# A change to a kernel

A Trainium2 kernel in raw Bass. Each change is traced through the code before it is run; then its result is given, and at the end why.

## The inputs

From the reference program:

~~~python
D_MODEL = 2048
BATCH = 1
SEQ = 256
DEPTH = 1
EPS = 1e-6
BLOCK_Q = 128
CONV_WIDTH = D_MODEL // 2
CONV_GROUPS = 8
CONV_TAPS = 3
FOX_HEAD_DIM = 128
FOX_HEADS = (D_MODEL // 2) // FOX_HEAD_DIM
FOX_WIDTH = FOX_HEADS * FOX_HEAD_DIM
MEM_TOKENS = 256
MEM_HEADS = 4
MEM_HEAD_DIM = (D_MODEL // 2) // MEM_HEADS
MEM_WIDTH = MEM_HEADS * MEM_HEAD_DIM
N_BRANCHES = 3
D_FF = 4 * D_MODEL
IN_COLS = 3 * CONV_WIDTH + 3 * FOX_WIDTH + FOX_HEADS + MEM_WIDTH + N_BRANCHES * D_MODEL
kernel_name = "hybrid_gated_conv_fox_memxattn_block"
_drawn_inputs = setup_inputs
def setup_inputs(seed: int = 0) -> dict:
    key = jax.random.key(seed)
    ks = jax.random.split(key, 20)
    f32 = jnp.float32
    def nrm(k, shape, fan_in):
        return jax.random.normal(k, shape, f32) * (fan_in ** -0.5)
    def gain(k, n):
        return 1.0 + 0.02 * jax.random.normal(k, (n,), f32)
    return {
        "x": jax.random.normal(ks[0], (BATCH, SEQ, D_MODEL), f32),
        "mem": jax.random.normal(ks[1], (BATCH, MEM_TOKENS, D_MODEL), f32),
        "norm1_g": gain(ks[2], D_MODEL),
        "w_in": nrm(ks[3], (D_MODEL, IN_COLS), D_MODEL),
        "b_f": jax.random.uniform(ks[4], (FOX_HEADS,), f32, minval=1.0, maxval=4.0),
        "conv_w": nrm(ks[5], (CONV_TAPS, CONV_WIDTH), CONV_TAPS),
        "fox_q_g": gain(ks[6], FOX_HEAD_DIM),
        "fox_k_g": gain(ks[7], FOX_HEAD_DIM),
        "mem_norm_g": gain(ks[8], D_MODEL),
        "w_mem_kv": nrm(ks[9], (D_MODEL, 2 * MEM_WIDTH), D_MODEL),
        "mem_q_g": gain(ks[10], MEM_HEAD_DIM),
        "mem_k_g": gain(ks[11], MEM_HEAD_DIM),
        "w_conv_out": nrm(ks[12], (CONV_WIDTH, D_MODEL), CONV_WIDTH),
        "w_fox_out": nrm(ks[13], (FOX_WIDTH, D_MODEL), FOX_WIDTH),
        "w_mem_out": nrm(ks[14], (MEM_WIDTH, D_MODEL), MEM_WIDTH),
        "w_out": nrm(ks[15], (D_MODEL, D_MODEL), D_MODEL),
        "norm2_g": gain(ks[16], D_MODEL),
        "w_up": nrm(ks[17], (D_MODEL, D_FF), D_MODEL),
        "w_down": nrm(ks[18], (D_FF, D_MODEL), D_FF),
    }
def setup_inputs(seed=0):
    import zlib
    import numpy as np
    out = dict(_drawn_inputs(seed))
    spreads = {}
    factors = {'norm1_g': 2.925,
     'fox_q_g': 27.696,
     'fox_k_g': 32.698,
     'mem_norm_g': 8.0,
     'mem_q_g': 8.0,
     'mem_k_g': 8.0,
     'norm2_g': 13.016}
    for name, (base, spread) in spreads.items():
        noise = np.random.default_rng([zlib.crc32(name.encode()), seed]).standard_normal(out[name].shape)
        drawn = base * np.exp(spread * noise) if base else spread * noise
        out[name] = __import__('jax').numpy.asarray(drawn.astype(out[name].dtype))
    for name, factor in factors.items():
        out[name] = (out[name] * factor).astype(out[name].dtype)
    return out
~~~

## The kernel

This version passes the check below. Parts that the changes do not touch are left out, as marked.

~~~python
from contextlib import ExitStack
import concourse.bass as bass
from concourse import mybir
F32 = mybir.dt.float32
F32R = mybir.dt.float32r
BF16 = mybir.dt.bfloat16
ALU = mybir.AluOpType
ACT = mybir.ActivationFunctionType
AX_X = mybir.AxisListType.X
P = 128
D = 2048
TOK = 2
# ... lines 13 to 16 left out
FH, MH = 8, 4
# ... lines 18 to 24 left out
RING = 4
# ... lines 26 to 28 left out
C_MQ = C_F + FH
C_GATE = C_MQ + CW
NBC = CW // COLS
NBD = D // COLS
B_KV = 0
B_MQ = B_KV + NBD
# ... lines 35 to 40 left out
B_GATE = B_CB + NBC
B_PROJ = B_GATE + 3 * NBD
B_WO = B_PROJ + 3 * NBD
B_FF = B_WO + NBD
QUARTERS = D_FF // D
B_END = B_FF + 2 * NBD * QUARTERS
def first(b):
    if b <= B_PROJ:
        return PPB * b
    if b <= B_WO:
        return PPB * B_PROJ + HALF * (b - B_PROJ)
    return PPB * B_PROJ + HALF * (B_WO - B_PROJ) + PPB * (b - B_WO)
def end(b):
    return first(b + 1) - 1
def block_of(n):
    return max(b for b in range(B_END) if first(b) <= n)
def by_dve(b):
    return b >= B_PROJ or B_CV <= b < B_CB
def banks_of(b):
    at = 4 if b in (B_KV + 2, B_WO + NBD - 1) else 2 * (b % 2)
    return [at, at + 1]
def emptied(b):
    return sum(by_dve(c) == by_dve(b) for c in range(b + 1))
G_MK = 0
G_MQ = G_MK + MH
G_FQ = G_MQ + MH
G_FK = G_FQ + FH // 2
G_CONV = G_FK + FH // 2
G_MERGED = G_CONV + CW // P
# ... lines 70 to 80 stand in the diff
CONV_SLOT = first(B_GATE)
STRAIGHT = 2
CONV_STEP = 2
def merged_end(j):
    return end(B_PROJ + 3 * j + 2)
def taken_at(b):
    return 18 + b if b < 2 else end(b) + 3
K_ORDER = ((0, 1, 2, 4, 3, 5, 6, 7),) * 3 + ((0, 1, 3, 2, 4, 7, 5, 6),)
FAST_AT = ((4, 7), (4, 7), (4, 7), (2, 5))
FAST_K = (3, 7)
FASTS = sum(len(at) for at in FAST_AT)
GROUPS = KT // PK
WIDE = 2 * COLS
FF_BLOCKS = 2 * D // WIDE
UPS = D // WIDE
FF_PIECES = FF_BLOCKS * 2 * GROUPS
C22, C12, C21, C11, P5, P6, P7, P1 = range(8)
S_1, S_2, S_3, S_4 = range(4)
T_1, T_3, T_2, T_4 = range(4)
PLAIN_PIECES = FF_PIECES - 2 * FASTS
GATE_FAST = (2, 5)
GATE_BLOCKS = (B_PROJ - B_GATE - STRAIGHT) // 2
def gate_piece(jb, at=0):
    return first(B_GATE + STRAIGHT) + 2 * (GROUPS * jb + at)
def gate_index(jb, at):
    return len(GATE_FAST) * jb + GATE_FAST.index(at)
def ff_piece(q, blk=0, at=0):
    return first(B_FF) + FF_PIECES * q + 2 * (GROUPS * blk + at)
def ff_place(n):
    q, m = divmod(n - first(B_FF), FF_PIECES)
    blk, m = divmod(m, 2 * GROUPS)
    return q, blk, m // 2, m % 2
def is_fast(n):
    if n < first(B_FF):
        return False
    _, blk, at, _ = ff_place(n)
    return at in FAST_AT[blk]
def plain(n):
    return n - sum(is_fast(m) for m in range(first(B_FF), n))
def fast_index(q, blk, at):
    return FASTS * q + sum(len(f) for f in FAST_AT[:blk]) + FAST_AT[blk].index(at)
def last_fast(q, blk):
    return fast_index(q, blk, FAST_AT[blk][-1])
def freed_by(n):
    if is_fast(n):
        return max((m for m in range(first(B_FF), n - n % 2) if is_fast(m)), default=-1)
    return max(m for m in range(n) if not is_fast(m) and plain(m) == plain(n) - RING)
def load_order(q):
    return sorted(range(ff_piece(q), ff_piece(q + 1)), key=lambda n: (freed_by(n), n))
R_N1, R_NM, R_N2, R_CW = 0, KT, 2 * KT, 3 * KT
R_FQ = R_CW + 3 * (CW // P)
R_FK = R_FQ + 1
R_MQ = R_FK + 1
R_MK = R_MQ + 2
R_WF = R_MK + 2
# ... lines 136 to 143 stand in the diff
MEM_SPANS = ((0, 256), (256, 512))
FOX_SPANS = ((0, P), (P, 3 * P))
def hi_groups(g):
    return max(0, g - G_MERGED)
class Steps:
    def __init__(self, dve, sem):
        self.dve, self.sem, self.n = dve, sem, 0
    def __call__(self, ins):
        self.n += 1
        ins.then_inc(self.sem, 1)
        self.dve.wait_ge(self.sem, self.n)
def build(nc, t, out):
    ctx = ExitStack()
    with ctx:
        def sb(name, shape, dt):
            return ctx.enter_context(nc.sbuf_tensor(name, shape, dt))
        def two_views(name_a, shape_a, dt_a, name_b, shape_b, dt_b):
            with ExitStack() as once:
                a = once.enter_context(nc.sbuf_tensor(name_a, shape_a, dt_a))
            return a, sb(name_b, shape_b, dt_b)
        def sem(name):
            return ctx.enter_context(nc.semaphore(name))
        raw_all = sb("raw", [P, RING, PK * COLS], F32)
        whi_all = sb("whi", [P, RING, PK * COLS], F32R)
        wlo_all = sb("wlo", [P, RING, PK * COLS], F32R)
        raw, whi, wlo = [[w[:, i, :].rearrange("p (k n) -> p k n", k=PK) for i in range(RING)]
                         for w in (raw_all, whi_all, wlo_all)]
# ... lines 171 to 209 left out
        sel, junk = two_views("sel", [P, FH, P], F32R, "junk", [P, TOK * COLS], F32)
# ... lines 211 to 222 left out
        q_sb = pool_f[:, 0:2048]
        k_sb = pool_f[:, 2048:4096]
        v_sb = pool_f[:, 4096:6144].rearrange("p (t n) -> p t n", t=TOK)
        mq_sb = pool_f[:, 6144:8192]
        mk_sb = pool_f[:, 8192:10240]
# ... lines 228 to 236 left out
        f_rows, f_sum = prob[:, 0:TOK * P], prob[:, TOK * P:TOK * P + FH]
# ... lines 238 to 251 left out
        bank_all = ctx.enter_context(nc.psum_tensor("bank", [P, 8, 512], F32))
        bank = [bank_all[:, i, :] for i in range(8)]
# ... lines 254 to 260 left out
        act_emptied, dve_emptied = sem("act_emptied"), sem("dve_emptied")
# ... lines 262 to 268 left out
        decay_made, decay_hi, decay_ready = sem("decay_made"), sem("decay_hi"), sem("decay_ready")
        tr_made, tr_hi, tr_taken = sem("tr_made"), sem("tr_hi"), sem("tr_taken")
        squares, var_ready, root_ready = sem("squares"), sem("var_ready"), sem("root_ready")
        mem_scaled, x_scaled = sem("mem_scaled"), sem("x_scaled")
        normed = sem("normed")
# ... lines 274 to 322 left out
        def source(b):
# ... lines 324 to 328 left out
            if b < B_WO:
                j, branch = divmod(b - B_PROJ, 3)
                return w_branch[branch][:, :, COLS * j:COLS * (j + 1)]
            j = b - B_WO
# ... lines 333 to 335 left out
        def _(sp):
# ... lines 337 to 342 left out
            def load_block(b):
                for k in range(0, KT if not B_PROJ <= b < B_WO else CW // P, PK):
# ... lines 345 to 397 left out
            def load_ff(n, src, base=0):
# ... lines 399 to 406 left out
                slot = plain(n) % RING
                sp.dma_start(raw[slot], src).then_inc(landed[slot], 16)
# ... lines 409 to 439 left out
        def _(pool):
# ... lines 441 to 452 left out
            pool.wait_ge(normed, 4)
            row = [ident[:, at:at + FH].unsqueeze(2).to_broadcast([P, FH, P]) for at in (0, 32)]
            pool.tensor_tensor(sel[:], row[0], row[1], ALU.add).then_inc(sel_ready, 1)
        @block.scalar
        def _(act):
            def split(n, base=0, base16=0):
                slot = plain(n) % RING
                act.wait_ge(landed[slot], base16 + 16 * (plain(n) // RING + 1))
                if n >= RING:
                    act.wait_ge(piece_used, base + (n - RING + 1))
                act.activation(whi[n % RING], raw[slot], ACT.Copy).then_inc(hi_ready, 1)
            def empty(b, outs, scale, func=ACT.Copy, base=0):
                act.wait_ge(piece_used, base + (max(end(b) + 1, KT)))
# ... lines 466 to 470 left out
                last.then_inc(act_emptied, 1)
            def by_head(region, c):
                v = region.rearrange("p (c t n) -> p c t n", t=TOK, n=P)
                return [v[:, 4 * c:4 * c + 4, tok, :] for tok in range(TOK)]
            def by_token(region, c):
                return [region[:, tok, COLS * c:COLS * (c + 1)] for tok in range(TOK)]
# ... lines 477 to 512 left out
            def conv_events(n):
                for c in range(CW // P):
                    s = CONV_SLOT + CONV_STEP * c
                    if n == s + 3:
                        g = G_CONV + c
                        act.wait_ge(tr_made, g + 1)
                        act.wait_ge(tr_taken, g)
                        act.activation(u_pad[:, 2:2 + TOK * P], bank[tr_bank(g)][:, 0:TOK * P],
                                       ACT.Copy).then_inc(pad_ready, 1)
                    if n == s + 4:
                        act.wait_ge(tr_taken, G_CONV + c + 1)
                        act.activation(y_parts[:, 0, c, :], y_sb, ACT.Copy).then_inc(y_hi, 1)
            for n in range(first(B_GATE + STRAIGHT)):
# ... lines 526 to 563 left out
                if n == 24:
                    v = wf_parts[:, 0:WF_WIDE * KT].rearrange("p (k a n) -> p a k n", a=2, n=FH)
                    act.activation(v[:, 0], wf_raw.rearrange("p (k n) -> p k n", n=FH),
# ... lines 567 to 577 left out
                    act.wait_ge(decay_made, 1)
                    act.activation(decay[:], o_bank[:, 0:TOK * P], ACT.Copy).then_inc(decay_hi, 1)
                for b in range(max(0, block_of(n) - 2), block_of(n) + 1):
                    if n != taken_at(b) or by_dve(b):
                        continue
                    if b == B_KV:
                        act.wait_ge(mem_scaled, 1)
                    if b == B_MQ:
                        act.wait_ge(x_scaled, 1)
                    if b < B_KV + NBC:
                        empty(b, by_head(mk_sb, b), r_mem)
                    elif b < B_MQ:
                        empty(b, by_token(mv_sb, b - NBC), r_mem)
                    elif b < B_FQ:
                        empty(b, by_head(mq_sb, b - B_MQ), r_x)
                    elif b < B_FK:
                        empty(b, by_head(q_sb, b - B_FQ), r_x)
                    elif b < B_FV:
                        empty(b, by_head(k_sb, b - B_FK), r_x)
                    elif b < B_CC:
                        empty(b, by_token(v_sb, b - B_FV), r_x)
                    elif b < B_CV:
                        empty(b, by_head(conv_u, b - B_CC), r_x)
                    elif b < B_GATE:
                        empty(b, by_head(conv_b, b - B_CB), r_x)
                    else:
                        if b == B_GATE:
# ... lines 605 to 614 stand in the diff
                for side in sides:
                    split(gate_piece(jb, at) + side)
                    conv_events(gate_piece(jb, at) + side)
            def gate_sums_hi(jb, at):
                f, n = gate_index(jb, at), gate_piece(jb, at)
                if f:
                    before = gate_piece(*((jb, GATE_FAST[0]) if at == GATE_FAST[1] else (jb - 1, GATE_FAST[1])))
                    act.wait_ge(piece_used, before + 2)
                for h in range(2):
                    act.wait_ge(gt_made, 3 * f + 1 + 2 * h)
                    act.activation(gt_hi[:, 2 * h:2 * h + 2, :], gt_raw[h], ACT.Copy).then_inc(gt_hi_ready, 1)
                for u in range(2):
                    act.wait_ge(landed[(n + u) % RING], 16 * ((n + u) // RING + 1))
                act.wait_ge(piece_used, n + 2 - RING)
                r = n % RING
                src, dst = [w[:, r:r + 2, :].rearrange("p r n -> p (r n)")[:, COLS:] for w in (raw_all, whi_all)]
                act.activation(dst, src, ACT.Copy).then_inc(hi_ready, 2)
            def sigmoids(jb, side):
                act.wait_ge(gate_summed, 2 * jb + side + 1)
                v = gate_half(jb, side)
                for tok in range(TOK):
                    last = act.activation(v[:, tok, :], v[:, tok, :], ACT.Sigmoid, scale=r_x[:, tok:tok + 1])
                last.then_inc(gate_ready, 1)
            for jb in range(GATE_BLOCKS):
                gate_upper(0, jb)
                gate_upper(1, jb, (0,))
                if jb == 0:
# ... lines 642 to 684 left out
            def wo_events(n):
                for j in range(NBD):
                    e = end(B_WO + j)
                    if n == e + 4:
                        act.wait_ge(dve_emptied, emptied(B_WO + j))
# ... lines 690 to 695 left out
                    for a in range(2):
                        if n == e + 6 + a:
                            g, pair = G_X2 + 2 * j + a, 2 * j + a
# ... lines 699 to 704 left out
                if n == end(B_WO + FAST_K[0] // 2) + 10:
                    s_hi(0, 0, s_up)
                if n == end(B_WO + NBD - 1) + 5:
                    square_root(6, 2)
            for n in range(first(B_PROJ), first(B_FF)):
# ... lines 710 to 713 left out
                for j in range(NBD):
                    for a in range(2):
                        if n == merged_end(j) + 6 + a:
                            plain_hi(G_MERGED + 2 * j + a, 4 * j + 2 * a, lhs_a)
                wo_events(n)
            def quarter(q, i):
# ... lines 720 to 757 left out
                def relu_square(blk, side):
                    at = FF_BLOCKS * q + blk - 1
                    z, count = halves[side], 2 * (UPS * q + blk - 1) + side + 1
# ... lines 761 to 766 left out
                    act.wait_ge(relu_ready, by_8 + TOK * count)
# ... lines 768 to 853 left out
        def _(dve):
# ... lines 855 to 859 left out
            def operand_lo(g, dst, k, gain):
# ... lines 861 to 866 left out
                last.then_inc(tr_taken, 1)
# ... lines 868 to 881 left out
            def plain_lo(g, k, dst, base=0, bk=None):
                dve.wait_ge(tr_hi, base + (hi_groups(g) + 1))
                dve.tensor_tensor(dst[:, 1, k:k + PK, :],
                                  bank[tr_bank(g) if bk is None else bk].rearrange("p (c n) -> p c n", c=PK),
                                  dst[:, 0, k:k + PK, :].bitcast(F32),
                                  ALU.subtract).then_inc(tr_taken, 1)
# ... lines 888 to 903 left out
            def head_squares(b, region, c, dst):
                dve.wait_ge(act_emptied, emptied(b))
                part = region[:, 1024 * c:1024 * (c + 1)]
                step(dve.tensor_tensor(junk[:], part, part, ALU.mult))
                step(dve.tensor_reduce(dst, junk[:].rearrange("p (c n) -> p c n", n=P), AX_X, ALU.add))
            def scale_heads(region, r, halves):
                v = region.rearrange("p (h a t n) -> p a t h n", a=halves, t=TOK, n=P)
# ... lines 911 to 916 left out
                last.then_inc(normed, 1)
            def head_taken(g, region, at, gains):
                dve.wait_ge(tr_made, g + 1)
                w = 512 // len(gains)
                for j, gain in enumerate(gains):
                    last = dve.tensor_scalar(region[:, 512 * at + w * j:512 * at + w * (j + 1)],
                                             bank[tr_bank(g)][:, w * j:w * (j + 1)], gain, None,
                                             ALU.mult)
                last.then_inc(tr_taken, 1)
            def conv_events(n):
                if n == CONV_SLOT + 2:
                    step(dve.memset(u_pad[:, 0:2], 0.0))
                for c in range(CW // P):
                    s = CONV_SLOT + CONV_STEP * c
                    if n == s + 3:
                        g = G_CONV + c
# ... lines 933 to 939 left out
                        dve.tensor_tensor(y_sb, tap_sum, bank[tr_bank(g)][:, 256:512],
                                          ALU.mult).then_inc(tr_taken, 1)
# ... lines 942 to 947 left out
            for n in range(first(B_GATE + STRAIGHT)):
# ... lines 949 to 970 left out
                if n in (19, 22):
                    c = (n - 19) // 3
                    head_squares(c, mk_sb, c, ss_k8[:, 8 * c:8 * c + 8])
                if n in (45, 51):
                    c = (n - 45) // 6
                    head_squares(B_MQ + c, mq_sb, c, ss_q8[:, 8 * c:8 * c + 8])
                if n in (60, 67):
                    c = (n - 60) // 7
                    head_squares(B_FQ + c, q_sb, c, ss_fq[:, 8 * c:8 * c + 8])
                if n in (76, 83):
                    c = (n - 76) // 7
                    head_squares(B_FK + c, k_sb, c, ss_fk[:, 8 * c:8 * c + 8])
                if n in (22, 52):
                    ss8, ss = (ss_k8, ss_mk) if n == 22 else (ss_q8, ss_mq)
                    pair = ss8.rearrange("p (h a t) -> p a h t", a=2, t=TOK)
                    step(dve.tensor_tensor(ss.rearrange("p (h t) -> p h t", t=TOK), pair[:, 0],
                                           pair[:, 1], ALU.add))
                    variance(ss, 8, 2 * P)
                if n == 68:
                    variance(ss_fq, 16, P)
                if n == 84:
                    variance(ss_fk, 16, P)
                if n == 24:
                    inverse_root(1, 8, ss_mk)
                if n == 54:
                    inverse_root(3, 8, ss_mq)
                if n == 70:
                    inverse_root(4, 16, ss_fq)
                if n == 86:
                    inverse_root(5, 16, ss_fk)
                if n == 25:
                    scale_heads(mk_sb, ss_mk, 2)
                if n == 55:
                    scale_heads(mq_sb, ss_mq, 2)
                if n == 72:
                    scale_heads(q_sb, ss_fq, 1)
                if n == 88:
                    scale_heads(k_sb, ss_fk, 1)
                j = n - X_AT
# ... lines 1010 to 1016 stand in the diff
                    if n == FQ_SLOT + 3 + j:
                        head_taken(G_FQ + j, q_sb, j, [q_gain[:, 0:1]])
                    if n == FK_SLOT + 3 + j:
                        head_taken(G_FK + j, k_sb, j, [col[:, R_FK:R_FK + 1]])
                for u in range(len(GATE_FAST)):
                    if n == 34 + 6 * u:
                        a21, a11, a22, a12 = [ga_raw[:, c, :] for c in range(4)]
                        s1, s2, s3, s4 = [gs_raw[:, c, :] for c in range(4)]
                        dve.wait_ge(ga_copied, u + 1)
                        dve.tensor_tensor(s1, a21, a22, ALU.add).then_inc(gs_made, 1)
                        dve.tensor_tensor(s3, a11, a21, ALU.subtract).then_inc(gs_made, 1)
                        dve.wait_ge(gs_made, 4 * u + 1)
                        dve.tensor_tensor(s2, s1, a11, ALU.subtract).then_inc(gs_made, 1)
                        dve.wait_ge(gs_made, 4 * u + 3)
                        dve.tensor_tensor(s4, a12, s2, ALU.subtract).then_inc(gs_made, 1)
                    if n == 37 + 6 * u:
                        dve.wait_ge(gs_hi_ready, u + 1)
                        dve.tensor_tensor(gs_parts[:, 1, u], gs_raw[:], gs_parts[:, 0, u].bitcast(F32),
                                          ALU.subtract).then_inc(gs_lo_ready, 1)
                if n == 26:
                    dve.wait_ge(wf_hi, 1)
                    v = wf_parts[:, 0:WF_WIDE * KT].rearrange("p (k a n) -> p a k n", a=2, n=FH)
                    dve.memset(wf_parts[:, WF_WIDE * KT:].bitcast(F32), 0.0)
                    step(dve.tensor_tensor(f_sum[0:WF_WIDE, :], ident[0:WF_WIDE, 0:FH],
                                           ident[0:WF_WIDE, FH:2 * FH], ALU.add))
                    dve.tensor_tensor(v[:, 1], wf_raw.rearrange("p (k n) -> p k n", n=FH),
                                      v[:, 0].bitcast(F32), ALU.subtract).then_inc(wf_lo, 1)
# ... lines 1044 to 1047 left out
                if n == F_SLOT + 7:
                    dve.wait_ge(f_summed, 1)
                    for tok in range(TOK):
                        s = slice(FH * tok, FH * (tok + 1))
                        step(dve.scalar_tensor_tensor(z_exp[:, s],
                                                      o_bank[:, 256 + s.start:256 + s.stop], r_x[:, tok:tok + 1],
                                                      b_f, ALU.mult, ALU.add))
                    step(dve.tensor_scalar(z_neg, z_exp, -1.0, None, ALU.mult))
                    dve.tensor_tensor(z_abs, z_exp, z_neg, ALU.max).then_inc(abs_ready, 1)
                if n == F_SLOT + 8:
                    dve.wait_ge(exp_ready, 1)
                    dve.tensor_scalar(z_exp, z_exp, 1.0, None, ALU.add).then_inc(one_more, 1)
                if n == F_SLOT + 9:
                    step(dve.memset(nlf_cols, 0.0))
                    dve.wait_ge(log_ready, 1)
                    a, c = [v.rearrange("p (t h) -> p t h", t=TOK) for v in (z_neg, z_abs)]
                    for at in (0, 32):
                        dve.scalar_tensor_tensor(nlf_cols[:, :, at:at + FH], a, 0.0, c, ALU.max,
                                                 ALU.add).then_inc(nlf_ready, 1)
                if n == F_SLOT + 15:
                    dve.wait_ge(decay_hi, 1)
                    dve.tensor_tensor(decay[32:64, :], o_bank[32:64, 0:TOK * P],
                                      decay[32:64, :].bitcast(F32), ALU.subtract).then_inc(decay_ready, 1)
                for b in (B_CV, B_CV + 1):
                    if n == taken_at(b):
                        dve.wait_ge(piece_used, end(b) + 1)
                        dve.wait_ge(act_emptied, emptied(B_CV - 1))
                        v = conv_u.rearrange("p (c t n) -> p c t n", t=TOK, n=P)
                        for tok in range(TOK):
                            u = v[:, 4 * (b - B_CV):4 * (b - B_CV) + 4, tok, :]
                            last = dve.scalar_tensor_tensor(
                                u, bank[banks_of(b)[tok]].rearrange("p (c n) -> p c n", n=P),
# ... lines 1080 to 1105 stand in the diff
                                          o_bank[:, 0:256 * m].rearrange("p (c n) -> p c n", c=m),
                                          lhs_b[:, 0, c:c + m, :].bitcast(F32),
                                          ALU.subtract).then_inc(pv_taken, 1)
                conv_events(n)
            def gate_lower(at, jb, sides=(0, 1)):
                for side in sides:
                    split(gate_piece(jb, at) + side)
                    conv_events(gate_piece(jb, at) + side)
            def gate_sums(jb, at):
                f, n = gate_index(jb, at), gate_piece(jb, at)
                for u in range(2):
                    dve.wait_ge(landed[(n + u) % RING], 16 * ((n + u) // RING + 1))
                r = n % RING
                b = raw_all[:, r:r + 2, :].rearrange("p r (k n) -> p (r k) n", k=PK)
                if f:
                    before = gate_piece(*((jb, GATE_FAST[0]) if at == GATE_FAST[1] else (jb - 1, GATE_FAST[1])))
                    dve.wait_ge(piece_used, before + 2)
                dve.tensor_tensor(gt_raw[0], b[:, 1:3, :], b[:, 0:1, :].to_broadcast([P, 2, COLS]),
                                  ALU.subtract).then_inc(gt_made, 1)
                dve.wait_ge(gt_made, 3 * f + 1)
                dve.tensor_tensor(gt_raw[1][:, 0, :], gt_raw[0][:, 1, :], b[:, 1, :], ALU.add).then_inc(gt_made, 1)
                dve.wait_ge(gt_made, 3 * f + 2)
                dve.tensor_tensor(gt_raw[1][:, 1, :], b[:, 3, :], gt_raw[1][:, 0, :],
                                  ALU.subtract).then_inc(gt_made, 1)
            def gate_sums_lo(jb, at):
                f, n = gate_index(jb, at), gate_piece(jb, at)
                for h, dst in enumerate((gt_lo_a, gt_lo_b)):
# ... lines 1133 to 1182 left out
            def add_to_x(b, j, base=0, basee=0):
                dve.wait_ge(piece_used, base + (end(b) + 1))
                dve.wait_ge(dve_emptied, basee + (emptied(b) - 1))
# ... lines 1186 to 1249 left out
            def wo_events(n):
                for j in range(NBD):
                    e = end(B_WO + j)
                    if n == taken_at(B_WO + j):
                        add_to_x(B_WO + j, j)
                    for a in range(2):
                        if n == e + 6 + a:
                            operand_lo(G_X2 + 2 * j + a, lhs_b, 4 * j + 2 * a, R_N2)
                e = end(B_WO + FAST_K[0] // 2)
# ... lines 1259 to 1262 left out
                e = end(B_WO + NBD - 1)
# ... lines 1264 to 1270 left out
            for n in range(first(B_PROJ), first(B_FF)):
# ... lines 1272 to 1275 left out
                for j in range(NBD):
                    for branch in range(3):
# ... lines 1278 to 1280 left out
                        dve.wait_ge(piece_used, end(b) + 1)
                        dve.wait_ge(act_emptied, emptied(B_GATE + STRAIGHT - 1))
# ... lines 1283 to 1296 left out
                    for a in range(2):
                        if n == merged_end(j) + 6 + a:
# ... lines 1299 to 1419 left out
        def _(pe):
# ... lines 1421 to 1446 left out
            def bank_free(b, base_a=0, base_d=0):
                if b <= B_KV + 2:
# ... lines 1449 to 1451 left out
                elif by_dve(b - 2):
                    pe.wait_ge(dve_emptied, base_d + emptied(b - 2))
                else:
                    pe.wait_ge(act_emptied, base_a + emptied(b - 2))
            def transposes(g, sources, bk=None):
                for i, src in enumerate(sources):
                    last = pe.transpose(bank[tr_bank(g) if bk is None else bk][:, P * i:P * (i + 1)],
                                        src, ident[:])
                last.then_inc(tr_made, 1)
            def token_tiles(src, k):
                return [src[:, tok, P * (k + j):P * (k + j + 1)] for j in range(PK) for tok in range(TOK)]
            def head_tiles(region, at):
                return [region[:, 512 * at + P * i:512 * at + P * (i + 1)] for i in range(4)]
# ... lines 1465 to 1467 left out
                return last
            def memory_scores(h):
                for tok in range(TOK):
                    last = fp32_sum(scores[:, 256 * tok:256 * (tok + 1)],
                                    [(mq_sb[:, 512 * h + 256 * c + P * tok:512 * h + 256 * c + P * (tok + 1)],
                                      mk_sb[:, 512 * h + 256 * c:512 * h + 256 * (c + 1)])
                                     for c in range(2)])
                last.then_inc(scores_made, 1)
            def fox_scores(h):
                q = q_sb[:, 256 * h:256 * (h + 1)]
                k = k_sb[:, 256 * h:256 * (h + 1)]
                pe.wait_ge(sel_ready, 1)
                pe.wait_ge(decay_ready, 1)
                dst = scores[:, 0:P]
                pe.matmul(dst, q[:, 0:P], k[:, 0:P], start=True, stop=False)
                pe.matmul(dst, sel[:, h, :], decay[:, 0:P], start=False, stop=False)
                pe.matmul(dst, ident_h[:], mask[:], start=False, stop=True)
                dst, own = scores[:, P:3 * P], scores[:, 2 * P:3 * P]
                pe.matmul(dst, q[:, P:2 * P], k, start=True, stop=False)
                pe.matmul(dst, sel[:, h, :], decay[:], start=False, stop=False)
                pe.matmul(own, ident_h[:], mask[:], start=False, stop=True).then_inc(scores_made, 1)
            pe.wait_ge(warm_ready, 1)
            for _ in range(WARM):
                pe.matmul(bank[7][:, 0:P], warm.bitcast(BF16), warm.bitcast(BF16), start=True, stop=True)
            pe.wait_ge(consts, 4)
            for m in range(first(B_GATE + STRAIGHT)):
                b = block_of(m)
# ... lines 1495 to 1511 stand in the diff
                        for part in (1, 0):
                            last = pe.matmul(o_bank[:, 0:TOK * P],
                                             wf_parts[:, WF_WIDE * kk:WF_WIDE * kk + P],
                                             lhs_a[:, part, kk, :], start=(kk == 0 and part == 1),
                                             stop=(kk == KT - 1 and part == 0))
                    last.then_inc(f_made, 1)
                if m == F_SLOT + 4:
                    pe.wait_ge(f_rows_ready, 1)
                    for tok in range(TOK):
                        last = pe.matmul(o_bank[:, 256 + FH * tok:256 + FH * (tok + 1)],
                                         f_rows[0:WF_WIDE, P * tok:P * (tok + 1)],
                                         f_sum[0:WF_WIDE, :], start=True, stop=True)
                    last.then_inc(f_summed, 1)
                if m == F_SLOT + 13:
                    pe.wait_ge(nlf_ready, 2)
                    pe.matmul(o_bank[:, 0:TOK * P], nlf_cols[:, 0, :], upto, start=True, stop=False)
# ... lines 1528 to 1535 stand in the diff
                        if k < MH:
# ... lines 1537 to 1543 stand in the diff
                                     for kt in range(2) for tok in range(TOK)]
                        else:
                            parts = [prob[:, 0:P], prob[:, P:2 * P], prob[:, 2 * P:3 * P]]
# ... lines 1547 to 1553 stand in the diff
                        if k == 0:
                            pe.wait_ge(decay_ready, 1)
                            pe.wait_ge(act_emptied, emptied(B_MQ - 1))
                        if k < MH:
                            for c in range(2):
                                v = slice(256 * k + P * c, 256 * k + P * (c + 1))
                                last = fp32_sum(o_bank[:, 256 * c:256 * (c + 1)],
                                                [(mv_sb[:, kt, v], prob_t[:, 256 * kt:256 * (kt + 1)])
                                                 for kt in range(TOK)])
                        else:
                            h = k - MH
                            v = slice(P * h, P * (h + 1))
                            pe.wait_ge(act_emptied, emptied(B_FV + h // 4))
                            pe.matmul(o_bank[:, 0:256], v_sb[:, 0, v], prob_t[:, 0:256],
                                      start=True, stop=False)
                            last = pe.matmul(o_bank[:, P:256], v_sb[:, 1, v], prob_t[:, 256:384],
# ... lines 1570 to 1576 stand in the diff
                        if c == 2:
                            pe.wait_ge(pv_taken, MH + FH)
                        transposes(G_CONV + c, [v[:, 256 * c + P * tok:256 * c + P * (tok + 1)]
                                                for v in (conv_u, conv_b) for tok in range(TOK)])
                if m == first(b):
                    bank_free(b)
                products(m, b, PK * (m - first(b)), lhs_b if b < B_MQ else lhs_a, KT)
            def half_group(n, side, k, at, lhs, stops):
                pe.wait_ge(lo_ready, n + 1)
                hi, lo = whi[n % RING], wlo[n % RING]
                for kk in range(PK):
                    for tok in range(TOK):
                        for i, (part, w) in enumerate(((1, hi), (0, hi), (0, lo))):
                            last = pe.matmul(bank[2 * side + tok],
                                             lhs[:, part, PK * k + kk, P * tok:P * (tok + 1)], w[:, kk, :],
                                             start=(at + kk == 0 and i == 0),
                                             stop=(tok in stops and kk == PK - 1 and i == 2))
                last.then_inc(piece_used, 1)
            def gate_group(jb, at):
                n, u = gate_piece(jb, at), GATE_FAST.index(at)
                f, r, begins, ends = gate_index(jb, at), n % RING, at == GATE_FAST[0], at == GATE_FAST[-1]
                b22, b11, b21 = [[w[:, r:r + 2, :].rearrange("p r (k n) -> p (r k) n", k=PK)[:, c, :]
                                  for w in (whi_all, wlo_all)] for c in (1, 2, 3)]
                t3, t1, t2, t4 = [(gt_hi[:, c, :], (gt_lo_a, gt_lo_b)[c // 2][:, c % 2, :]) for c in range(4)]
                a11, a12 = [[lhs_a[:, part, PK * at + c, P:2 * P] for part in range(2)] for c in range(PK)]
                a22 = [lhs_a[:, part, PK * at + 1, 0:P] for part in range(2)]
                s1, s2, s3, s4 = [[gs_parts[:, part, u, c, :] for part in range(2)]
# ... lines 1604 to 1610 left out
                pe.wait_ge(gs_lo_ready, len(GATE_FAST))
                pe.wait_ge(gt_lo_ready, 2 * f + 2)
                product(C21, a22, t4)
                pe.wait_ge(lo_ready, n + 2)
                product(C12, s4, b22)
                product(C11, a12, b21)
                if begins and jb:
                    pe.wait_ge(gate_combined, 4 * jb)
                elif begins:
                    pe.wait_ge(tr_taken, G_MERGED)
                    pe.wait_ge(pv_taken, MH + FH)
                product(P1, a11, b11).then_inc(gate_fast_made, 1)
                product(P6, s2, t2).then_inc(gate_fast_made, 1)
                product(P7, s3, t3).then_inc(gate_fast_made, 1)
                product(P5, s1, t1).then_inc(piece_used, 2)
            for jb in range(GATE_BLOCKS):
                for at in range(GROUPS):
                    if at in GATE_FAST:
                        gate_group(jb, at)
                        continue
                    for side in range(2):
                        if at == 0 and jb:
                            pe.wait_ge(gate_summed, 2 * (jb - 1) + side + 1)
                        elif at == 0:
                            pe.wait_ge(act_emptied, emptied(B_GATE + STRAIGHT - 2 + side))
                        half_group(gate_piece(jb, at) + side, side, at, at, lhs_a,
                                   (0, 1) if at == GROUPS - 1 else ())
# ... lines 1638 to 1644 stand in the diff
                            transposes(g, token_tiles(x_sb, NBD * j + PK * a))
            for m in range(first(B_PROJ), first(B_FF)):
# ... lines 1647 to 1653 stand in the diff
                            transposes(g, token_tiles(stage, PK * a))
                wo_events(m)
                if m == first(b):
                    bank_free(b)
                if b < B_WO:
                    branch = (b - B_PROJ) % 3
                    if m == first(B_PROJ):
                        pe.wait_ge(y_lo, CW // P)
                        pe.wait_ge(pv_taken, MH + FH)
                    lhs, at = ((y_parts, 0), (lhs_b, 0), (lhs_b, CW // P))[branch]
                    products(m, b, PK * (m - first(b)), lhs[:, :, at:at + CW // P, :], CW // P)
                    continue
                if b == B_WO:
                    pe.wait_ge(tr_taken, G_MERGED + m - first(b) + 1)
                products(m, b, PK * (m - first(b)), lhs_a, KT)
            def fast_group(n, q, blk, at, lhs, sums):
                k, r = K_ORDER[blk][at], n % RING
                u, begins, ends = FAST_K.index(k), at == FAST_AT[blk][0], at == FAST_AT[blk][-1]
                b11, b22, b21 = [[w[:, r:r + 2, :].rearrange("p r (k n) -> p (r k) n", k=PK)[:, c, :]
                                  for w in (whi_all, wlo_all)] for c in (1, 2, 3)]
                t1, t2, t3, t4 = [(t_hi[:, c, :], t_lo[:, c, :]) for c in (T_1, T_2, T_3, T_4)]
                a11, a12 = [[lhs[:, part, PK * k + c, P:2 * P] for part in range(2)] for c in range(PK)]
                a22 = [lhs[:, part, PK * k + 1, 0:P] for part in range(2)]
                s1, s2, s3, s4 = [[sums[:, part, u, c, :] for part in range(2)]
                                  for c in (S_1, S_2, S_3, S_4)]
                def product(to, a, b):
                    own, closes = to >= P5, ends if to >= P5 else at == GROUPS - 1
# ... lines 1681 to 1689 left out
                if begins:
                    number = FF_BLOCKS * q + blk
                    if number == 0:
                        pe.wait_ge(dve_emptied, emptied(B_FF - 1))
                        pe.wait_ge(tr_taken, G_FF)
                    else:
                        pe.wait_ge(combined, 3 * number)
                        if 0 < blk <= UPS:
                            pe.wait_ge(tr_taken, G_FF + GROUPS * q + 4 * blk)
# ... lines 1699 to 1708 left out
            for n in range(ff_piece(0), ff_piece(QUARTERS)):
# ... lines 1710 to 1712 left out
                if is_fast(n):
                    if number == 0:
# ... lines 1715 to 1717 left out
                        pe.wait_ge(tr_taken, G_X2 + k + 1)
# ... lines 1719 to 1721 left out
                    if blk == UPS:
                        pe.wait_ge(tr_taken, G_FF + GROUPS * q + k + 1)
# ... lines 1724 to 1728 left out
                if at == 0 and number == 0:
                    pe.wait_ge(dve_emptied, emptied(B_WO + 2))
                elif at == 0:
                    pe.wait_ge(c_out, 2 * (number - 1) + side + 1)
                if number == 0:
                    wo_events(n)
                    pe.wait_ge(tr_taken, G_X2 + k + 1)
                if blk == UPS:
                    pe.wait_ge(tr_taken, G_FF + GROUPS * q + k + 1)
# ... lines 1738 to 1748 left out
def kernel(**inputs):
# ... lines 1750 to 1758 left out
    inputs["cols"] = np.concatenate(
        gains + [tiles(np.asarray(inputs["w_in"])[:, C_F:C_F + FH]),
                 np.broadcast_to(np.asarray(inputs["b_f"]), (P, FH))], axis=1)
# ... lines 1762 to 1771 left out
~~~

## The check

Each version is built for the chip and then run in the instruction-level simulator with its race detector on. The run must end, and the outputs must be finite and agree with the reference within bounds. A version can fail by a data race, a semaphore race, a deadlock, NaN or inf, wrong values, a read of memory that it has not written, or a refusal by the build. The simulator fills memory that was never written with NaN and refuses most reads of bytes that still belong to an earlier tile.

## Change 1, to the kernel above

~~~diff
--- before.py
+++ after.py
@@ -70,11 +70,8 @@
 G_X2 = G_MERGED + 2 * NBD
 G_FF = G_X2 + 2 * NBD
 def tr_bank(g):
-    return 7 if g < G_CONV else 4 + g % 4 if g < G_X2 else 6 + g % 2
-def mem_slot(h):
-    return 64 + 8 * h
-def fox_slot(h):
-    return 96 + 6 * h
+    return (6, 4, 5, 7)[g % 4] if g < G_FQ else 7 if g < G_CONV else 4 + g % 4 if g < G_X2 else 6 + g % 2
+HEAD_SLOTS = [64 + 8 * h for h in range(MH)] + [96 + 5 * h for h in range(FH + 2)]
 MK_SLOT, MQ_SLOT, FQ_SLOT, FK_SLOT = 28, 60, 76, 92
 X_AT = 16
 F_SLOT = first(B_MQ)
@@ -136,8 +133,6 @@
 WF_WIDE = 2 * FH
 R_BF = R_WF + KT * FH
 R_ALL = R_BF + FH
-def head_slot(k):
-    return mem_slot(k) if k < MH else fox_slot(k - MH)
 def out_chunk(k):
     return FH + 2 * k if k < MH else k - MH
 MEM_T_PARTS = (1, 1, 1, 1, 2, 2, 4, 4)
@@ -605,10 +600,9 @@
                             act.wait_ge(pv_made, MH + FH)
                         empty(b, by_token(gates, b - B_GATE), r_x, ACT.Sigmoid)
                 for k in range(MH + FH):
-                    s = head_slot(k)
-                    if n == s + 3:
+                    if n == HEAD_SLOTS[k] + 3:
                         exponentials(k, MEM_SPANS if k < MH else FOX_SPANS)
-                    if n == s + 9:
+                    if n == HEAD_SLOTS[k + 2] + 3:
                         attention_out_hi(k, out_chunk(k), 2 if k < MH else 1)
                 conv_events(n)
             def gate_upper(at, jb, sides=(0, 1)):
@@ -1010,7 +1004,7 @@
                 if j % 2 == 0 and 0 <= j // 2 < PPB:
                     operand_lo_raw(KT + j // 2, lhs_a, PK * (j // 2), R_N1)
                 for j in range(4):
-                    if n == MK_SLOT + 3 + 2 * j:
+                    if n == MK_SLOT + 3 + j:
                         head_taken(G_MK + j, mk_sb, j, [col[:, R_MK:R_MK + 1], col[:, R_MK + 1:R_MK + 2]])
                     if n == MQ_SLOT + 3 + j:
                         head_taken(G_MQ + j, mq_sb, j, [q_gain[:, 1:2], q_gain[:, 2:3]])
@@ -1080,26 +1074,25 @@
                                 r_x[:, tok:tok + 1], u, ALU.mult, ALU.mult)
                         last.then_inc(dve_emptied, 1)
                 for k in range(MH + FH):
-                    s = head_slot(k)
                     spans = MEM_SPANS if k < MH else FOX_SPANS
-                    if n == s + 3:
+                    if n == HEAD_SLOTS[k] + 3:
                         dve.wait_ge(scores_made, k + 1)
                         for i, (a, b) in enumerate(spans):
                             last = dve.tensor_reduce(neg_max[:, i:i + 1], scores[:, a:b], AX_X, ALU.max,
                                                      negate=True)
                         last.then_inc(max_ready, 1)
-                    if n == s + 4:
+                    if n == HEAD_SLOTS[k] + 4:
                         dve.wait_ge(exp_done, 2 * (k + 1))
                         step(dve.reciprocal(p_inv, p_sum))
                         for i, (a, b) in enumerate(spans):
                             last = dve.tensor_scalar(prob[:, a:b], prob[:, a:b], p_inv[:, i:i + 1], None,
                                                      ALU.mult)
                         last.then_inc(p_normed, 1)
-                    if n == s + 7:
+                    if n == HEAD_SLOTS[k + 1] + 3:
                         w = 512 if k < MH else 384
                         dve.wait_ge(pt_made, k + 1)
                         dve.tensor_copy(prob_t[:, 0:w], p_bank[:, 0:w]).then_inc(pt_taken, 1)
-                    if n == s + 9:
+                    if n == HEAD_SLOTS[k + 2] + 3:
                         c, m = out_chunk(k), 2 if k < MH else 1
                         dve.wait_ge(o_hi, k + 1)
                         dve.tensor_tensor(lhs_b[:, 1, c:c + m, :],
@@ -1495,17 +1488,25 @@
                 if m < KT:
                     both_blocks(m)
                     continue
+                if m == MK_SLOT:
+                    pe.wait_ge(normed, 1)
+                    pe.wait_ge(act_emptied, emptied(B_KV + 2))
+                    for j in range(4):
+                        transposes(G_MK + j, head_tiles(mk_sb, j))
+                if m == MQ_SLOT:
+                    pe.wait_ge(normed, 2)
+                    pe.wait_ge(tr_taken, G_MQ)
+                    pe.wait_ge(decay_ready, 1)
+                    for j in range(4):
+                        transposes(G_MQ + j, head_tiles(mq_sb, j))
                 for j in range(4):
-                    for slot, gap, g, region, count in ((MK_SLOT, 2, G_MK, mk_sb, 1),
-                                                        (MQ_SLOT, 1, G_MQ, mq_sb, 2),
-                                                        (FQ_SLOT, 1, G_FQ, q_sb, 3),
-                                                        (FK_SLOT, 1, G_FK, k_sb, 4)):
-                        if m == slot + gap * j:
+                    for slot, g, region, count in ((FQ_SLOT, G_FQ, q_sb, 3), (FK_SLOT, G_FK, k_sb, 4)):
+                        if m == slot + j:
                             pe.wait_ge(normed, count)
-                            if g + j:
-                                pe.wait_ge(tr_taken, g + j)
+                            pe.wait_ge(tr_taken, g + j)
                             transposes(g + j, head_tiles(region, j))
                 if m == F_SLOT:
+                    pe.wait_ge(tr_taken, G_MK + 1)
                     pe.wait_ge(op_ready, KT + PPB)
                     pe.wait_ge(wf_lo, 1)
                     for kk in range(KT):
@@ -1528,8 +1529,7 @@
                     pe.matmul(o_bank[:, P:TOK * P], nlf_cols[:, 1, :], upto[:, 0:P], start=False,
                               stop=True).then_inc(decay_made, 1)
                 for k in range(MH + FH):
-                    s = head_slot(k)
-                    if m == s:
+                    if m == HEAD_SLOTS[k]:
                         if k:
                             pe.wait_ge(exp_done, 2 * k)
                         pe.wait_ge(tr_taken, (G_MQ + k if k < MH else G_FK + (k - MH) // 2) + 1)
@@ -1537,7 +1537,7 @@
                             memory_scores(k)
                         else:
                             fox_scores(k - MH)
-                    if m == s + 4:
+                    if m == HEAD_SLOTS[k + 1]:
                         pe.wait_ge(p_normed, k + 1)
                         if k < MH:
                             parts = [prob[:, 256 * tok + P * kt:256 * tok + P * (kt + 1)]
@@ -1547,7 +1547,7 @@
                         for i, src in enumerate(parts):
                             last = pe.transpose(p_bank[:, P * i:P * (i + 1)], src, ident[:])
                         last.then_inc(pt_made, 1)
-                    if m == s + 6:
+                    if m == HEAD_SLOTS[k + 2]:
                         pe.wait_ge(pt_taken, k + 1)
                         if k:
                             pe.wait_ge(pv_taken, k)
@@ -1570,7 +1570,7 @@
                                              start=False, stop=True)
                         last.then_inc(pv_made, 1)
                 for c in range(CW // P):
-                    if m == CONV_SLOT + CONV_STEP * c:
+                    if m == CONV_SLOT + CONV_STEP * (c - c % 2):
                         pe.wait_ge(dve_emptied, 2)
                         pe.wait_ge(act_emptied, emptied(B_CB + c // 4))
                         pe.wait_ge(tr_taken, max(G_CONV, G_CONV + c - 3))
@@ -1638,7 +1638,7 @@
             def wo_events(m):
                 for j in range(NBD):
                     for a in range(2):
-                        if m == end(B_WO + j) + 3 + a:
+                        if m == end(B_WO + j) + 4:
                             g = G_X2 + 2 * j + a
                             pe.wait_ge(dve_emptied, emptied(B_WO + j))
                             pe.wait_ge(tr_taken, g - 1)
@@ -1647,7 +1647,7 @@
                 b = block_of(m)
                 for j in range(NBD):
                     for a in range(2):
-                        if m == merged_end(j) + 3 + a:
+                        if m == merged_end(j) + 4:
                             g = G_MERGED + 2 * j + a
                             pe.wait_ge(merged_ready, j + 1)
                             pe.wait_ge(tr_taken, g - 3)
~~~

### Trace

1. The diff, in order.
 - `tr_bank`: for `g < G_FQ` the bank becomes `(6, 4, 5, 7)[g % 4]` instead of 7; `HEAD_SLOTS` (4 + 10 entries) replaces `mem_slot`, `fox_slot` and `head_slot`.
 - ScalarE: exponentials at slot k + 3, `attention_out_hi` at slot k+2 + 3.
 - VectorE: MK `head_taken` at `MK_SLOT + 3 + j`; max, normalise, `prob_t` copy and output low part on the new slots.
 - PE: four MK transposes at once, four MQ transposes at once, FQ/FK kept one per slot, a new `tr_taken` wait at `F_SLOT`.
 - PE: scores at slot k, probability transposes at slot k+1, P·V at slot k+2.
 - PE: conv transposes in pairs; X2 and merged transposes both at `+ 4`.

2. Numbers. The rearrange of a 512-column bank into `PK` pieces of 256 gives PK = 2, so with KT = 16 a wide block has 8 pieces. The groups are `G_MK` = 0, `G_MQ` = 4, `G_FQ` = 8, `G_FK` = 12, `G_CONV` = 16 and `G_MERGED` = 24. MK groups 0..3 go to banks 6, 4, 5, 7, and MQ groups 4..7 to the same. Slots are 64, 72, 80, 88, 96, 101, ..., 141. Index k + 2 is at most 13, inside 14 entries.

3. Which banks hold `scores`, `p_bank` and `o_bank`? Their definitions are left out. Printed lines constrain them. `banks_of` gives 0..3 to the running blocks. `if c == 2: pe.wait_ge(pv_taken, MH + FH)` guards conv group 18, bank 4 + 18 % 4 = 6, so `o_bank` fits bank 6; the new `F_SLOT` wait on group 0 (bank 6) agrees. Bank 7 cannot be `scores`: in the old code MQ groups sat in bank 7 until slot 66, while head 0 wrote scores at 64 after `tr_taken` 5 only. That leaves banks 4 and 5 for `scores` and `p_bank`, in an order not shown.

4. MK at m = 28. Block 2 fills banks 4 and 5 in pieces 16..23. ScalarE empties it at n = 26, and PE waits `act_emptied` for `emptied(B_KV + 2)`. `normed` 1 comes from VectorE at n = 25. Four groups go into four different banks, and VectorE takes them at n = 31..34. At m = 32 PE waits `tr_taken >= 1` before the forget sum enters `o_bank`, so bank 6 has been read by then. This place is ordered.

5. MQ at m = 60. `tr_taken >= 4` says all MK groups have left banks 6, 4, 5, 7. `decay_ready` follows both reads of `o_bank`, since VectorE waited `decay_hi` first. VectorE raises `normed` to 2 at n = 55. PE then fills bank 6 with group 4, bank 4 with group 5, bank 5 with group 6 and bank 7 with group 7.

6. How does VectorE empty these? `if n == MQ_SLOT + 3 + j` gives group 4 at n = 63, group 5 at 64, group 6 at 65 and group 7 at 66. `tr_taken` reaches 5, 6, 7, 8 in that order.

7. Does head 0 respect banks 4 and 5? At m = 64 PE executes `pe.wait_ge(tr_taken, (G_MQ + k if k < MH else ...) + 1)` with k = 0, which is `tr_taken >= 5`. `exp_done` is skipped by `if k:`. Then `memory_scores(0)` writes all 512 columns of `scores`. Value 5 only covers bank 6. If `scores` is bank 4, group 5 needs value 6; if bank 5, group 6 needs value 7. Neither is awaited.

8. Could another wait carry the order? Before m = 64 the products of piece 63 need VectorE's low part of piece 63, while groups 5 and 6 are read in VectorE iterations 64 and 65. `bank_free(b)` and `products` of m = 64 stand after the heads in the PE loop. ScalarE cannot supply it: no printed wait there refers to these reads before head 0. VectorE can run up to about three pieces ahead because of the ring, so a lucky schedule reads in time, yet no semaphore says so. The PSUM page of the Trainium skill says a PE write and a VectorE access to one bank and quadrant at once raise a collision, and asks for semaphores by bank. The finding is an unordered PE write against the VectorE read in `head_taken`, with an operand of MQ overwritten if VectorE is late.

9. Head 1 at m = 72 needs `exp_done` 2, which comes after VectorE's max at n = 67, hence after all four MQ reads. Head 0's probability transposes need `p_normed` 1, from n = 68. So `p_bank` and `o_bank` are covered; only the first scores write is exposed.

10. Middle trip, m = 80: P·V of head 0 waits `pt_taken` 1 (n = 75), transposes of head 1 wait `p_normed` 2 (n = 76), and scores of head 2 wait `exp_done` 4. Is `prob` rewritten too early? VectorE at slot k + 3 waits `pt_made` k for the copy before it raises `max_ready` k + 1. The body of `exponentials` is left out, but the values it needs come from that `max_ready`. Is `prob_t` rewritten too early? P·V of k - 1 is issued ahead of the transposes whose `pt_made` the copy awaits, and the tensor engine page states that matmuls complete in program order. No cycle appears here.

11. Last heads: head 11 scores at 131, transposes at 136, P·V at 141, and outputs at n = 144. FK groups are taken at n = 95..98; head 4 at 96 needs `tr_taken` 13, from n = 95. Nothing stalls.

12. Conv pairs: c = 0, 1 at m = 144 use banks 4 and 5. PE has by then waited `p_normed` 12 and `pt_taken` 12, so scores and `p_bank` are drained. At 148, c = 2 waits all `pv_taken`. At 152, c = 5 needs `tr_taken` 18, from n = 149; at 156, c = 7 needs 20, from n = 153. Each precedes its PE slot.

13. X2 and merged pairs: for a = 1 the waits `g - 1` and `g - 3` cover the group that last held the bank, and neither asks for the group just written at the same m. No deadlock follows from moving a = 0 by one piece.

14. Weighing: the remaining moves are ordered. The one fault met is head 0's scores at m = 64 after `tr_taken >= 5`, while MQ groups in banks 4 and 5 may still be unread. It is unordered on every schedule, so the race detector should report it ahead of any wrong value. The doubt left is the unseen definition of `scores`. The forecast is a data race.

Verdict before the run: it fails with a data race (chance of passing: 12 in 100).

### Result

The version failed with a data race.

~~~text
PsumBankConflict: PSUM bank conflict (core 0): PE WRITE(bank) and the earlier DVE READ(bank) both use PSUM bank 4, partitions 0-31, and nothing orders them: the earlier instruction is DVE instruction #181 and engine PE is only synchronized with DVE instructions through #178.
Prior Instruction I-3897 : DVE TensorScalarPtr out=[dt.float32@wide_set+6912:[[12288, 128], [1, 256]]] in=[dt.float32@bank_set+2304:[[4096, 128], [1, 256]], dt.float32@sm_set+220:[[240, 128], [1, 1]]] op0=AluOpType.mult reverse0=False op1=AluOpType.bypass reverse1=False apply_transpose=False is_tensor_scalar_addr=False is_scalar_tensor_tensor=False is_tensor_tensor_scan=False negate_second_output=False  update:S[tr_taken]++1
Current Instruction I-7005 :  PE Matmult wait:S[tr_taken]>=5 out=[dt.float32@bank_set+2048:[[4096, 128], [1, 256]]] in=[dt.float32@wide_set+8192:[[12288, 128], [1, 256]], dt.float32@wide_set+6144:[[12288, 128], [1, 128]]] start_tensor_calc=True stop_tensor_calc=False tile_size=(128, 128) tile_position=(0, 0) 
~~~

## Trying a fix

Steps 7 and 8 found it: instruction #181 is group 5's second read at 2304, bank 4 = `scores`; PE's `tr_taken` 5 covers only group 4. Head 0 must await 6. This wait keeps the batching and bank map; step 9 already covers groups 6 and 7.

~~~diff
--- before.py
+++ after.py
@@ -1533,5 +1533,5 @@
                         if k:
                             pe.wait_ge(exp_done, 2 * k)
-                        pe.wait_ge(tr_taken, (G_MQ + k if k < MH else G_FK + (k - MH) // 2) + 1)
+                        pe.wait_ge(tr_taken, (G_MQ + max(k, 1) if k < MH else G_FK + (k - MH) // 2) + 1)
                         if k < MH:
                             memory_scores(k)
~~~

Head 0 now waits for `tr_taken` 6, so both reads of bank 4 precede its scores; the other heads keep their counts. The sixth increment comes at n = 64 on VectorE. Piece 64 reuses the ring slot of piece 60, which PE has finished, and group 5 was transposed at m = 60, so no cycle appears. The remaining risk is a later fault in the regrouped transposes or in left-out lines, though the printed waits cover them. Chance of passing: 88 in 100.

The patched version passed the check.

The run confirms that `tr_taken` 6 lets head 0's scores pass the race detector; the patched version was not run on a chip. The patch cures the fault: 6 is the least count that includes group 5, so no order is added beyond need. The overlap that it removes, of head 0's scores with group 5's read, is the fault itself. The batching and the bank map stay. The printed waits cannot vouch for the left-out lines, as the try has it; for those there is only the pass.

## Why change 1 failed

The deciding rule is in the Trainium skill's PSUM page: a TensorE write and a VectorE access to one bank and quadrant must be ordered by a semaphore, whatever the addresses. Before the change all MQ groups used bank 7, so head 0's scores shared no bank with them and its old count was enough. On a chip an overlap raises `PSUM_COLLISION` and corrupts reads.

The trace in hindsight. The forecast was right, and steps 6 and 7 decided it. One clause of step 3 is false: in the old code head 0 did not come after `tr_taken` 5 only, since PE had already waited for 7 at m = 63 before group 7's transposes. Group 7 in bank 7 needed 8, so bank 7 is still excluded as `scores`. Step 3 inferred the places of `scores`, `p_bank` and `o_bank` from the guards, because their definitions are left out, and step 7 therefore kept two cases; the message settles which holds. Step 10 left the body of `exponentials` open; the pass of the patched version, where that code is unchanged, raises no objection to it. Step 8's lucky schedule does not help, since the check wants an order.

To carry over. When transposes that shared one PSUM bank are spread over several, check that some wait of each later writer, direct or through other semaphores, covers the last read of the bank it writes: of these banks, a wait for the first group alone protects only the one that group now occupies.
